# A change to a kernel

A Trainium2 kernel in Tile. Each change is traced through the code before it is run; then its result is given, and at the end why.

## The inputs

From the reference program:

~~~python
D_MODEL = 1024
BATCH = 1
SEQ = 512
DEPTH = 2
HY_WIDTH = D_MODEL // 4
HY_GROUPS = 4
ATT_WIDTH = D_MODEL // 2
ATT_HEADS = 4
ATT_HEAD_DIM = ATT_WIDTH // (2 * ATT_HEADS)
POOL_WINDOWS = (2, 4, 8, 16)
POOL_WIDTH = D_MODEL - HY_WIDTH - ATT_WIDTH
POOL_GROUP = POOL_WIDTH // len(POOL_WINDOWS)
IN_WIDTH = 3 * HY_WIDTH + 3 * ATT_WIDTH + POOL_WIDTH
ROPE_THETA = 500000.0
ROPE_DIM = ATT_HEAD_DIM // 4
Q_BLOCK = 128
HY_EMB = 33
HY_BANDS = (HY_EMB - 1) // 2
HY_FILTER_HIDDEN = 64
HY_DECAY_TARGET = 1e-2
HY_FAST_DECAY = 0.3
HY_SLOW_DECAY = 1.5
HY_SHIFT = 0.0
N_GROUPS = 4
EXPERTS_PER_GROUP = 4
N_EXPERTS = N_GROUPS * EXPERTS_PER_GROUP
TOP_K_IN_GROUP = 2
D_EXPERT = 256
PLE_DIM = 256
LN_EPS = 1e-5
RMS_EPS = 1e-5
DN_ALPHA = (2 * DEPTH) ** 0.25
DN_BETA = (8 * DEPTH) ** -0.25
kernel_name = 'hybrid_hyena_diffattn_pool_hmoe_encoder'
~~~

The reference program's inputs, by name, type and shape:

~~~text
x: float32 [1, 512, 1024]
p: float32 [2, 1, 512, 256]
ln0_g: float32 [1024]
ln0_b: float32 [1024]
w_in: float32 [2, 1024, 2560]
hy_conv_w: float32 [2, 3, 768]
hy_conv_b: float32 [2, 768]
hy_fw1: float32 [2, 33, 64]
hy_fb1: float32 [2, 64]
hy_freq1: float32 [2, 64]
hy_fw2: float32 [2, 64, 64]
hy_fb2: float32 [2, 64]
hy_freq2: float32 [2, 64]
hy_fw3: float32 [2, 64, 512]
hy_bias: float32 [2, 256]
att_lq1: float32 [2, 64]
att_lk1: float32 [2, 64]
att_lq2: float32 [2, 64]
att_lk2: float32 [2, 64]
att_subln_g: float32 [2, 128]
pool_w: float32 [2, 4, 64, 64]
pool_b: float32 [2, 4, 64]
pool_scale: float32 [2, 256]
w_out: float32 [2, 1024, 1024]
ln1_g: float32 [2, 1024]
ln1_b: float32 [2, 1024]
moe_wgc: float32 [2, 1024, 4]
moe_bgc: float32 [2, 4]
moe_wgf: float32 [2, 1024, 16]
moe_bgf: float32 [2, 16]
moe_w1: float32 [2, 16, 1024, 256]
moe_w3: float32 [2, 16, 1024, 256]
moe_w2: float32 [2, 16, 256, 1024]
ple_wg: float32 [2, 1024, 1024]
ple_bg: float32 [2, 1024]
ple_wp: float32 [2, 256, 1024]
ln2_g: float32 [2, 1024]
ln2_b: float32 [2, 1024]
~~~

## The kernel

This version passes the check below. Parts that the changes do not touch are left out, as marked.

~~~python
import contextlib
import math
import numpy as np
import concourse.bass as bass
import concourse.tile as tile
from concourse import mybir
F32 = mybir.dt.float32
F32R = mybir.dt.float32r
BF16 = mybir.dt.bfloat16
I32 = mybir.dt.int32
AF = mybir.ActivationFunctionType
OP = mybir.AluOpType
AX = mybir.AxisListType
PSUM = bass.MemoryType.PSUM
DRAM = bass.MemoryType.DRAM
D = 1024
S = 512
NT = 4
DEPTH = 2
IN_W = 2560
NE = 16
ALPHA = (2 * DEPTH) ** 0.25
LN_EPS = 1e-5
RMS_EPS = 1e-5
MAGIC = 12582912.0
TWO_PI_HI = 6.28125
TWO_PI_LO = 2.0 * math.pi - 6.28125
C_ID = 0
C_TRI = 128
C_ALT = 256
C_COS = 520
C_SIN = 584
C_DESC = 648
C_PINV = 652
C_PW = 684
C_ROW = 686
C_IOTA = 690
C_N = 818
VEC = [
# ... lines 40 to 42 left out
VOFF = {}
# ... lines 44 to 47 left out
NVEC = _o
# ... lines 49 to 57 left out
    ang = np.concatenate([ang, ang], -1).astype(np.float64)
    cos = np.cos(ang).astype(f4)
    sin = np.sin(ang).astype(f4)
    sin[:, :8] *= -1
    c[:, C_COS:C_COS + 64] = cos.reshape(4, 128, 16).transpose(1, 0, 2).reshape(128, 64)
    c[:, C_SIN:C_SIN + 64] = sin.reshape(4, 128, 16).transpose(1, 0, 2).reshape(128, 64)
    c[:, C_DESC:C_DESC + 4] = 4.0 - np.arange(4)
    for ct in range(2):
        for half in range(2):
            w = 2 << (2 * ct + half)
            pos = np.concatenate([np.arange(8), np.arange(S - 8, S)])
            lo = np.clip(pos - w // 2, 0, S - 1)
            hi = np.clip(pos + w // 2 - 1, 0, S - 1)
            c[half * 64:half * 64 + 64, C_PINV + ct * 16:C_PINV + ct * 16 + 16] = 1.0 / (hi - lo + 1)
            c[half * 64:half * 64 + 64, C_PW + ct] = 1.0 / w
    c[:, C_ROW:C_ROW + 4] = np.arange(4) * 128 + np.arange(128)[:, None] - S
    c[:, C_IOTA:C_IOTA + 128] = np.arange(128)
    out["cst"] = c
    n = np.arange(256)[:, None].astype(np.float64)
    j = np.arange(256)[None, :].astype(np.float64)
    th = 2 * np.pi / 1024
    tf = np.zeros((2, 256, 512), np.float64)
    tf[0, :, :256] = np.cos(th * (2 * j) * (n + 0.5))
    tf[0, :, 256:] = np.sin(th * (2 * j + 1) * (n + 0.5))
    tf[1, :, :256] = np.sin(th * (2 * j + 2) * (n + 0.5))
    tf[1, :, 256:] = np.cos(th * (2 * j + 1) * (n + 0.5))
    out["tabf"] = tf.astype(f4)
    m = np.arange(258)[None, :].astype(np.int64)
    q = np.arange(256)[:, None].astype(np.int64)
    ti = np.zeros((2, 512, 258), np.float64)
    ti[0, :256] = np.cos(th * ((2 * q * m) % 1024))
    ti[0, 256:] = np.sin(th * (((2 * q + 1) * m) % 1024))
    ti[1, :256] = np.sin(th * ((2 * q * m) % 1024))
    ti[1, 256:] = np.cos(th * (((2 * q + 1) * m) % 1024))
    ti[1, :, 256:] = 0.0
    ti[0, :, 257:] = 0.0
    out["tabi"] = ti.astype(f4)
    t = np.linspace(0.0, 1.0, S, dtype=f4)[:, None]
    wpos = (f4(2.0 * math.pi) * np.arange(S, dtype=f4)[:, None] / f4(S)).astype(f4)
    bands = np.linspace(1e-4, 15, 16, dtype=f4)[None, :]
    a = (wpos * bands).astype(f4).astype(np.float64)
    z = np.concatenate([t, np.cos(a).astype(f4), -np.sin(a).astype(f4)], -1)
    zp = np.concatenate([z, np.zeros((1, 33), f4)], 0)
    order = np.concatenate([np.arange(0, 257), [512], np.arange(511, 255, -1), [512, 512]])
    out["zt"] = np.ascontiguousarray(zp[order].T.astype(f4))
    deltas = np.linspace(math.log(1e-2) / 1.5, math.log(1e-2) / 0.3, 256, dtype=f4)[None, :]
    win = np.exp((-t * np.abs(deltas)).astype(f4).astype(np.float64)).astype(f4)
    winp = np.concatenate([win, np.zeros((1, 256), f4)], 0)
    i = np.arange(256)
    w4 = np.stack([np.concatenate([winp[i], winp[i + 1]], -1),
                   np.concatenate([winp[511 - i], winp[512 - i]], -1)])
    out["win"] = np.ascontiguousarray(w4.astype(f4))
    return out
SLOT = 1056
HALF = 544
def _view(t, shape):
    if len(shape) == 2:
        return t
    letters = "abcdef"[:len(shape) - 1]
    return t.rearrange(f"p ({' '.join(letters)}) -> p {' '.join(letters)}", **dict(zip(letters, shape[1:])))
def flat(t):
    n = len(t.shape) - 1
    if n == 1:
        return t
    letters = " ".join("abcdef"[:n])
    return t.rearrange(f"p {letters} -> p ({letters})")
class Trunk:
    NSLOT = 33
    NHALF = 7
    FSTEPS = (1, 1), (1, 2), (1, 4), (1, 5)
    P_A = 6, 3
    H = 1, 4, 2, 1
    WAIT = [0] * 8
    W = [[3, 3, 1.5, 1.5, 3, 1.5, 1, 1]] * 4
    N = 5, 2, 2, 1
    R = 6,
    E_END = 13
    PLE_AT = 8
    P_END = 5, 3
    P_LN = 16, 2
    P_MOE = 14, 3
    def __init__(self, ctx, tc, A, C, out, dbg=None):
        self.ctx, self.tc, self.nc = ctx, tc, tc.nc
        self.A, self.C, self.out, self.dbg = A, C, out, dbg or {}
        pool = lambda name, bufs=1, **kw: ctx.enter_context(tc.tile_pool(name=name, bufs=bufs, **kw))
        self.cp = pool("const")
        self.pp = pool("ps", 8, space=PSUM)
        self.big = pool("big", 2)
        self.slots = pool("slots")
        self.xp = pool("xe", 2)
        self.sm = pool("small", 2)
        self.dp = pool("dram", space=DRAM)
        self.units, self.pos, self.nraw, self.nsplit = [], 0, 0, 0
        self.raws, self.parts, self.pwp, self.kxs, self.ple1, self.sums = {}, {}, {}, {}, {}, {}
        self.ahead_raw, self.ahead_split = 4, 2
        self.cur, self.credit, self.stop, self.fresh, self.last = None, 0.0, 0, False, None
    def s4(self, shape, name, dt=F32):
        n = int(np.prod(shape[1:]))
        return _view(self.slots.tile([128, n], dt, name=name, tag="s4", bufs=self.NSLOT,
                                     padded_shape=[128, SLOT]), shape)
    def s2(self, shape, name, dt=F32):
        n = int(np.prod(shape[1:]))
        return _view(self.slots.tile([128, n], dt, name=name, tag="s2", bufs=self.NHALF,
                                     padded_shape=[128, HALF * 4 // mybir.dt.size(dt)]), shape)
    def ps(self, name):
        return self.pp.tile([128, 512], F32, name=name, tag="bank")
    def dump(self, name, ap):
        if name in self.dbg:
            self.nc.gpsimd.dma_start(self.dbg[name], ap)
    def mm3(self, ps, a, b, start, stop):
        mm = self.nc.tensor.matmul
        mm(ps, a[0], b[0], start=start, stop=False)
        mm(ps, a[0], b[1], start=False, stop=False)
        mm(ps, a[1], b[0], start=False, stop=stop)
    def split(self, hi, lo, src):
        self.nc.scalar.copy(hi, src)
        self.nc.vector.tensor_sub(lo, src, hi.bitcast(F32))
    def add(self, srcs, shape, emit):
        self.units.append((srcs, shape, emit))
    def pump(self, upto_raw, upto_split):
        nc = self.nc
        while self.nraw <= min(upto_raw, len(self.units) - 1):
            srcs, shape, _ = self.units[self.nraw]
            raw = self.s4([128] + shape, "raw")
            for view, src in srcs:
                nc.sync.dma_start(view(raw), src)
            self.raws[self.nraw] = raw
            self.nraw += 1
        while self.nsplit <= min(upto_split, self.nraw - 1):
            _, shape, _ = self.units[self.nsplit]
            raw = self.raws.pop(self.nsplit)
            hi, lo = self.s4([128] + shape, "whi", F32R), self.s4([128] + shape, "wlo", F32R)
            self.split(flat(hi), flat(lo), flat(raw))
            self.parts[self.nsplit] = (hi, lo)
            self.nsplit += 1
    def fill(self, n=1):
        for _ in range(n):
            while self.pos < len(self.units) and not self.work(None):
                pass
        self.credit = 0.0
    def fill_us(self, us):
        self.credit += us
        while self.credit > 0 and self.pos < self.stop:
            self.work(1)
    def work(self, pieces):
        p = self.pos
        if self.cur is None:
            self.pump(p, p)
            self.cur = self.units[p][2](self.parts.pop(p))
            self.fresh = True
        done = 0
        for us in self.cur:
            done += 1
            self.credit -= us
            if self.fresh and us:
                self.fresh = False
                self.pump(p + self.ahead_raw, p + self.ahead_split)
            if done == pieces:
                return done
        self.cur = None
        self.pos += 1
        return done
    def row_bcast(self, src, n):
        return bass.AP(tensor=src.tensor, offset=src.offset, ap=[[0, 128], [1, n]])
    def gain(self, g, b):
        out = []
        for src in (g, b):
            t = self.s4([128, 1024], "gain")
            self.nc.sync.dma_start(t, self.row_bcast(src, 1024))
            out.append(t)
        return out
    def rsqrt(self, out, x, scale, eps, n):
        nc = self.nc
        xh = self.sm.tile([128, n], F32, name="rs_x", tag=f"rsx{n}")
        nc.vector.tensor_scalar(xh, x, -0.5 * scale, -0.5 * eps, op0=OP.mult, op1=OP.add)
        half = self.sm.tile([128, n], I32, name="rs_h", tag=f"rsh{n}")
        nc.vector.tensor_scalar(half, xh.bitcast(I32), 1, None, op0=OP.logical_shift_right)
        y = self.sm.tile([128, n], I32, name="rs_y", tag=f"rsy{n}")
        nc.vector.tensor_scalar(y, half, -1.0, 1597463007.0 + 1073741824.0 - 4194304.0, op0=OP.mult, op1=OP.add)
        y = y.bitcast(F32)
        t = self.sm.tile([128, n], F32, name="rs_t", tag=f"rst{n}")
        for step in range(3):
            dst = out if step == 2 else y
            if n == 1:
                nc.vector.scalar_tensor_tensor(t, y, y, xh, op0=OP.mult, op1=OP.mult)
            else:
                nc.vector.tensor_mul(t, y, y)
                nc.vector.tensor_mul(t, t, xh)
            nc.vector.scalar_tensor_tensor(dst, t, 1.5, y, op0=OP.add, op1=OP.mult)
    def behind(self):
        return self.tc.issue_after(self.last) if self.last is not None else contextlib.nullcontext()
    def ln(self, x, y, gb, sums=None, eps=LN_EPS):
        nc = self.nc
        rs = self.sm.tile([128, 1], F32, name="lnrs")
        if sums is None:
            st = self.sm.tile([128, 2, 6], F32, name="bnst")
            nc.vector.bn_stats(st[:, 0], x[:, 0:512])
            nc.vector.bn_stats(st[:, 1], x[:, 512:1024])
            mv = self.sm.tile([128, 2], F32, name="bnmv")
            nc.vector.bn_aggr(mv, st)
            mean, var, scale = mv[:, 0:1], mv[:, 1:2], 1.0
        else:
            mean, var, scale = sums
        nc.vector.scalar_tensor_tensor(y, x, mean, gb[0], op0=OP.subtract, op1=OP.mult)
        self.rsqrt(rs, var, scale, eps, 1)
        self.last = nc.vector.scalar_tensor_tensor(y, y, rs, gb[1], op0=OP.mult, op1=OP.add).ins
    def moments(self, x, sums):
        nc = self.nc
        mean = self.sm.tile([128, 1], F32, name="lnmean", bufs=4)
        neg = self.sm.tile([128, 1], F32, name="lnneg", bufs=4)
        nc.vector.tensor_scalar(neg, sums[:, 0:1], sums[:, 1:2], -1.0 / 1024, op0=OP.add, op1=OP.mult)
        var = self.sm.tile([128, 1], F32, name="lnvar", bufs=4)
        nc.scalar.activation(self.s2([128, 1024], "lnsq", BF16), x, AF.Square, bias=neg, accum_out=var)
        nc.vector.tensor_scalar(mean, neg, -1.0, None, op0=OP.mult)
        return mean, var, 1.0 / 1024
    def transpose_hl(self, src, hi, lo):
        nc = self.nc
        for half in range(2):
            ps = self.ps("tr")
            for k in range(4):
                c = (half * 4 + k) * 128
                nc.tensor.transpose(ps[:, k * 128:(k + 1) * 128], src[:, c:c + 128], self.ident)
            ks = slice(half * 4, half * 4 + 4)
            self.split(hi[:, ks], lo[:, ks], ps.rearrange("p (k n) -> p k n", k=4))
    def stream_tile(self, h, hT, t):
        ts = slice(t * 128, (t + 1) * 128)
        self.transpose_hl(h, hT[0][:, :, ts], hT[1][:, :, ts])
    def new_hT(self):
        return [self.big.tile([128, 8, 512], F32R, name=f"hT{x}", tag="big") for x in range(2)]
    def setup(self):
# ... lines 288 to 294 left out
        self.ones = self.cp.tile([128, 128], F32, name="ones")
        nc.vector.memset(self.ones, 1.0)
        self.tri_b = self.cp.tile([128, 128], BF16, name="tri_b")
        nc.vector.tensor_copy(self.tri_b, cst[:, C_TRI:C_TRI + 128])
        self.ones_b = self.cp.tile([128, 128], BF16, name="ones_b")
        nc.vector.memset(self.ones_b, 1.0)
    def setup_late(self):
# ... lines 302 to 309 left out
        self.vec = self.cp.tile([128, NVEC], F32, name="vec")
        nc.vector.tensor_copy(self.vec, ps[:, :NVEC])
        self.pw = self.cp.tile([128, DEPTH * 2, 128], F32, name="pw")
# ... lines 313 to 319 left out
        for _ in range(2):
            x = self.xp.tile([128, 1024], F32, name="xe", tag="xe")
            nc.vector.memset(x, 0.0)
    def lam(self):
# ... lines 324 to 331 left out
        s = self.sm.tile([128, 2, 2], F32, name="lam_s")
        nc.vector.tensor_reduce(s, lq[:, :, :, 0], axis=AX.X, op=OP.add)
        nc.scalar.activation(s, s, AF.Exp)
        self.nlam = self.cp.tile([128, DEPTH], F32, name="nlam")
# ... lines 336 to 339 left out
    def lam_init(i):
        return 0.8 - 0.6 * math.exp(-0.3 * i)
    def v(self, name, row):
        o = VOFF[name] + row
        return self.vec[:, o:o + 1]
    def filter_hidden(self):
        nc, A = self.nc, self.A
        NP = 516
# ... lines 348 to 359 left out
        for step in (1, 2):
            fr, fb = self.v(f"hy_freq{step}", 0), self.v(f"hy_fb{step}", 0)
            bias = self.sm.tile([128, 1], F32, name="fbias")
            nc.vector.tensor_mul(bias, fr, fb)
            arg = self.hdn
            for h in range(2):
                ps = self.ps("fh")
                hs = slice(h * (NP // 2), (h + 1) * (NP // 2))
                nc.tensor.matmul(ps[:, :NP // 2], w[:k], x[:k, hs], start=True, stop=True)
                if step == 2 and h == 0:
                    arg = self.s2([128, NP], "farg")
                nc.scalar.activation(arg[:, hs], ps[:, :NP // 2], AF.Identity, scale=fr, bias=bias)
# ... lines 372 to 380 left out
    def load_forward(self):
        self.tabf = []
        for b in range(2):
            t = self.s4([128, 2, 512], "tabf")
            self.nc.sync.dma_start(t, self.C["tabf"][b].rearrange("(n p) f -> p n f", p=128))
            self.tabf.append(t)
    def load_inverse(self):
        self.tabi = []
        for b in range(2):
            t = self.s4([128, 4, 258], "tabi")
            self.nc.sync.dma_start(t, self.C["tabi"][b].rearrange("(n p) f -> p n f", p=128))
            self.tabi.append(t)
    def filters(self, i):
# ... lines 394 to 419 left out
        for ct in range(2):
            cs = slice(ct * 128, ct * 128 + 128)
            sq = self.sm.tile([128, 2], F32, name="ksum")
            ed = self.sm.tile([128, 2], F32, name="kend")
# ... lines 424 to 436 left out
            tot = self.sm.tile([128, 1], F32, name="ktot")
            nc.vector.tensor_add(tot, sq[:, 0:1], sq[:, 1:2])
            rs = self.sm.tile([128, 1], F32, name="krs")
# ... lines 440 to 453 left out
    def add_proj_t(self, i, col, evac):
        w = self.A["w_in"][i]
        st = {}
        def emit(q):
            def f(wp):
                if q == 0:
                    st["ps"] = [self.ps("pj") for _ in range(2)]
                for k in range(4):
                    for c in range(2):
                        self.mm3(st["ps"][c], [x[:, k, c * 128:(c + 1) * 128] for x in wp],
                                 [x[:, q * 4 + k] for x in self.hT], q == 0 and k == 0, q == 1 and k == 3)
                    if q == 1 and k == 3:
                        for c in range(2):
                            evac(c, st["ps"][c])
                    yield 1.28
            return f
# ... lines 470 to 475 left out
        def evac(c, ps):
            if c == 0:
                st["o"] = self.hx[part] = self.s4([128, 2, 512], f"hx{part}")
            ct = part * 2 + c
            w = [self.v("hy_conv_w", i * 18 + r * 6 + ct) for r in range(3)]
            o = st["o"][:, c]
            nc.scalar.activation(o, ps, AF.Identity, scale=w[1], bias=self.v("hy_conv_b", i * 6 + ct))
            nc.vector.scalar_tensor_tensor(o[:, 1:], ps[:, :511], w[0], o[:, 1:], op0=OP.mult, op1=OP.add)
            nc.vector.scalar_tensor_tensor(o[:, :511], ps[:, 1:], w[2], o[:, :511], op0=OP.mult, op1=OP.add)
        self.add_proj_t(i, part * 256, evac)
    def hyena_conv(self, i, ct):
# ... lines 487 to 517 left out
        y512 = self.sm.tile([128, 1], F32, name="y512")
# ... lines 519 to 542 left out
    def new_y(self, tile_no, src):
        y = self.s4([128, 2, 512], "YT", F32R)
        self.split(y[:, 0], y[:, 1], src)
        self.YT[tile_no] = y
    def add_pool(self, i):
        def evac(c, ps):
            PD = 16
            u = self.s2([128, 512 + 2 * PD], "pu")
            self.nc.vector.memset(u[:, :PD], 0.0)
            self.nc.vector.memset(u[:, PD + 512:], 0.0)
            self.nc.scalar.copy(u[:, PD:PD + 512], ps)
            self.pu[c] = u
        self.add_proj_t(i, 2304, evac)
    def pool_mix(self, i, c):
        nc = self.nc
        PD = 16
        W = 512 + 2 * PD
# ... lines 560 to 563 left out
        for step in range(1, 2 * c + 2):
            nlo, nhi = lo + r, hi - r
            nxt = self.s2([128, W], "pwin")
            last = step == 2 * c + 1
            p0 = 64 if last else 0
            nc.vector.tensor_add(nxt[p0:, nlo:nhi], win[p0:, nlo - r:nhi - r], win[p0:, nlo + r:nhi + r])
            if last:
# ... lines 571 to 583 left out
        bs = self.sm.tile([128, 1], F32, name="pbs")
# ... lines 585 to 590 left out
    def add_head(self, i, j, before=None):
        w = self.A["w_in"][i]
        st = {"w": []}
        def mms(ps, t, q, wp):
            for k in range(2):
                self.mm3(ps[:, :384], [x[:, q * 2 + k, t * 128:(t + 1) * 128] for x in self.hT],
                         [x[:, k] for x in wp], q == 0 and k == 0, q == 3 and k == 1)
        def emit(q):
            def f(wp):
                st["w"].append(wp)
                if before is not None:
                    if q < 3:
                        yield 0.01
                        return
                    self.new_u()
                    before(0)
                    for t in range(NT):
                        self.stream_tile(self.h[t], self.hT, t)
                        if t + 1 < NT:
                            before(t + 1)
                        ps = self.ps("pj")
                        for n, x in enumerate(st["w"]):
                            mms(ps, t, n, x)
                        self.head_evac(t, ps)
                        yield 15.36 if t == NT - 1 else 0
                    return
                if q == 0:
                    st["ps"] = [self.ps("pj") for _ in range(NT)]
                if q == 3:
                    self.new_u()
                for t in range(NT):
                    mms(st["ps"][t], t, q, wp)
                    if q == 3:
                        self.head_evac(t, st["ps"][t])
                    yield 0.96
            return f
        for q in range(4):
            srcs = [((lambda r, s=s: r[:, :, s * 128:(s + 1) * 128]),
                     w[q * 256:(q + 1) * 256, 768 + s * 512 + j * 128:768 + s * 512 + (j + 1) * 128]
                     .rearrange("(k p) n -> p k n", p=128)) for s in range(3)]
            self.add(srcs, [2, 384], emit(q))
    def new_u(self):
        self.uqk = self.s4([128, NT, 4, 64], "uqk")
        self.uv = self.s2([128, NT, 128], "uv")
    def head_evac(self, t, ps):
        self.nc.scalar.copy(flat(self.uqk[:, t]), ps[:, 0:256])
        self.nc.scalar.copy(self.uv[:, t], ps[:, 256:384])
# ... lines 638 to 673 left out
    def attention(self, i, j):
# ... lines 675 to 677 left out
        def scores(t):
            ts = slice(t * 128, (t + 1) * 128)
            mx = self.sm.tile([128, 2], F32, name="mx")
            sm = self.sm.tile([128, 2], F32, name="smx")
# ... lines 682 to 689 left out
            rs = self.sm.tile([128, 2], F32, name="rsm")
# ... lines 691 to 694 left out
        def transposes(t):
            if t % 2 == 0:
                st["aT"] = [self.s4([128, NT, 256], "aT", F32R) for _ in range(2)]
            p = st.pop(t)
            pt = self.ps("at")
            for k in range(NT):
                nc.tensor.transpose(pt[:, k * 128:(k + 1) * 128], p[:, 0, k * 128:(k + 1) * 128], self.ident)
            hs = slice((t % 2) * 128, (t % 2) * 128 + 128)
            self.split(st["aT"][0][:, :, hs], st["aT"][1][:, :, hs], pt.rearrange("p (k n) -> p k n", k=NT))
        def values(half):
            if half == 0:
                st["o"] = self.ps("ov")
            o = st["o"][:, half * 256:(half + 1) * 256]
            for k in range(NT):
                self.mm3(o, [vh[:, x, k] for x in range(2)], [x[:, k] for x in st["aT"]], k == 0, k == NT - 1)
        W = self.WAIT
# ... lines 711 to 727 left out
        g = self.sm.tile([128, 1], F32, name="sg")
# ... lines 729 to 731 left out
        if j == 3:
            y = self.s4([128, 2, 512], "YT", F32R)
            nc.scalar.activation(y[:, 0], o, AF.Copy, scale=g)
            nc.vector.scalar_tensor_tensor(y[:, 1], o, g, y[:, 0].bitcast(F32), op0=OP.mult, op1=OP.subtract)
        else:
            og = self.s2([128, 512], "og")
            nc.scalar.activation(og, o, AF.Copy, scale=g)
# ... lines 739 to 742 left out
        rs = self.sm.tile([128, NT], F32, name="ors")
# ... lines 744 to 756 left out
    def add_mix(self, i, rows, c, first):
# ... lines 758 to 762 left out
        def emit(n):
            def f(wp):
                if n == 0:
                    st["ps"] = [self.ps("mo") for _ in range(NT)]
                last = n == len(parts) - 1
                for t in range(NT):
                    for k, r in enumerate(parts[n]):
                        y = self.YT[r]
                        self.mm3(st["ps"][t], [y[:, x, t * 128:(t + 1) * 128] for x in range(2)],
                                 [x[:, k] for x in wp], n == 0 and k == 0, last and k == len(parts[n]) - 1)
                    if last:
                        nc.vector.scalar_tensor_tensor(self.h[t][:, cs], self.h[t][:, cs], ALPHA if first else 1.0,
                                                       st["ps"][t], op0=OP.mult, op1=OP.add)
                    yield 0.64 * len(parts[n])
            return f
# ... lines 778 to 780 left out
    def add_last_mix(self, i):
        def emit(wp):
            self.wlast = wp
            yield 0.01
        self.add([(lambda r: r, self.A["w_out"][i][640:768])], [1024], emit)
    def last_mix(self, t):
        y = self.YT[5][0]
        self.lm[t] = [self.ps("mo") for _ in range(2)]
        for c in range(2):
            self.mm3(self.lm[t][c], [y[:, x, t * 128:(t + 1) * 128] for x in range(2)],
                     [x[:, c * 512:(c + 1) * 512] for x in self.wlast], True, True)
    def last_sum(self, t):
        h, rs = self.h[t], self.YT[5][1]
        sums = self.sm.tile([128, 2], F32, name="lnsum", bufs=4)
        with self.behind():
            for c in range(2):
                cs = slice(c * 512, (c + 1) * 512)
                self.nc.vector.scalar_tensor_tensor(h[:, cs], self.lm[t][c], rs[:, t:t + 1], h[:, cs], op0=OP.mult,
                                                    op1=OP.add, accum_out=sums[:, c:c + 1])
            self.sums[t] = self.moments(h, sums)
    def norm1(self, i, t):
        h = self.h[t]
        self.ln(h, h, self.gb, self.sums.pop(t))
        self.nc.gpsimd.dma_start(self.hd[t * 128:(t + 1) * 128], h)
        self.nc.gpsimd.dma_start(self.yd[t * 128:(t + 1) * 128, 512:], h[:, 512:])
        self.dump(f"h1_{i}_{t}", h)
    def gate_weights(self, i):
        nc, A = self.nc, self.A
        raw = self.sm.tile([128, 8, 20], F32, name="gwr", bufs=1)
        nc.sync.dma_start(raw[:, :, 0:4], A["moe_wgc"][i].rearrange("(k p) n -> p k n", p=128))
        nc.sync.dma_start(raw[:, :, 4:20], A["moe_wgf"][i].rearrange("(k p) n -> p k n", p=128))
        gb = self.sm.tile([128, 20], F32, name="gb", bufs=1)
        for src, a, n in ((A["moe_bgc"][i], 0, 4), (A["moe_bgf"][i], 4, 16)):
            nc.sync.dma_start(gb[:, a:a + n], self.row_bcast(src, n))
        gw = self.sm.tile([128, 2, 8, 20], F32R, name="gwhl", bufs=1)
        self.split(gw[:, 0], gw[:, 1], raw)
        self.gate = gw, gb
    def logits(self, half):
# ... lines 819 to 824 left out
        ls = self.sm.tile([128, 256], F32, name="lgs", bufs=1)
# ... lines 826 to 830 left out
    def rt(self, shape, name, dt=F32):
        return self.sm.tile(shape, dt, name="rt_" + name, bufs=1)
    def route(self, i):
# ... lines 834 to 844 left out
        def first_max(x, m, name):
            red(m, x)
            o = rt(B4, name)
            nc.vector.tensor_tensor(o, x, bc(m), op=OP.is_equal)
            nc.vector.tensor_mul(o, o, desc)
            f = rt([128, NT], name + "f")
            red(f, o)
            nc.vector.tensor_tensor(o, o, bc(f), op=OP.is_equal)
            return o
# ... lines 854 to 865 left out
        sg = rt([128, NT], "sg")
# ... lines 867 to 872 left out
        M = rt([128, 2, NT, 4, 4], "M")
# ... lines 874 to 876 left out
        M = self.M = M.rearrange("p k t g j -> p k t (g j)")
# ... lines 878 to 886 left out
        MM = rt([128, 2, NT, 16], "MM")
# ... lines 888 to 911 left out
    def one_hots(self, blk, rt):
        nc = self.nc
        rank = self.rank
        if blk:
            rank = rt([128, 2, NT], "rankb")
            nc.vector.tensor_scalar(rank, self.rank, -128.0 * blk, None, op0=OP.add)
        hot = self.s4([128, 2, NT, 128], "hot", F32R)
        for k in range(2):
            nc.vector.tensor_tensor(hot[:, k], self.iota[:, None, :].to_broadcast([128, NT, 128]),
                                    rank[:, k, :, None].to_broadcast([128, NT, 128]), op=OP.is_equal)
        return hot
    def placed(self, hot, values):
        tb = self.ps("tb")
        for k in range(2):
            for t in range(NT):
                self.nc.tensor.matmul(tb[:, 0:16], hot[:, k, t], values[:, k, t], start=(k == 0 and t == 0),
                                      stop=(k == 1 and t == NT - 1))
        return tb[:, 0:16]
    def row_table(self, blk, hot, rt):
        tok = rt([128, 16], f"tok{blk}", I32)
        tb = self.placed(hot, self.MV)
        self.nc.vector.tensor_scalar(tok, tb, float(S), None, op0=OP.add)
        if blk == 0:
            self.own = rt([128, NT], "own")
            self.nc.vector.scalar_tensor_tensor(self.own, self.cst[:, C_DESC:C_DESC + 4], 128.0,
                                                tb[:, NE - 1:NE].to_broadcast([128, NT]), op0=OP.mult, op1=OP.add)
        return tok
    def gate_table(self, blk, hot, rt):
        gate = rt([128, 16], f"gate{blk}")
        self.nc.vector.tensor_copy(gate, self.placed(hot.bitcast(F32), self.MW))
        return gate
    def ple_prep(self, i):
        nc = self.nc
        p = self.s4([128, NT, 256], "p")
        nc.sync.dma_start(p, self.A["p"][i, 0].rearrange("(t p) d -> p t d", p=128))
        self.pT = [self.s4([128, 2, 512], "pT", F32R) for _ in range(2)]
        for k in range(2):
            ps = self.ps("ppt")
            for t in range(NT):
                nc.tensor.transpose(ps[:, t * 128:(t + 1) * 128], p[:, t, k * 128:(k + 1) * 128], self.ident)
            hp = self.s2([128, 512], "hp")
            nc.scalar.activation(hp, ps, AF.Copy, scale=0.5 / ALPHA)
            self.split(self.pT[0][:, k], self.pT[1][:, k], hp)
    def add_pwp(self, i, c):
        cs = slice(c * 512, (c + 1) * 512)
        def emit(wp):
            self.pwp[c] = [self.s4([128, 2, 512], "pwp") for _ in range(2)]
            for t in range(NT):
                ps = self.ps("pw")
                for k in range(2):
                    self.mm3(ps, [x[:, k, t * 128:(t + 1) * 128] for x in self.pT], [x[:, k] for x in wp],
                             k == 0, k == 1)
                self.nc.scalar.copy(self.pwp[c][t // 2][:, t % 2], ps)
                yield 1.28
        self.add([(lambda r: r, self.A["ple_wp"][i][:, cs].rearrange("(k p) n -> p k n", p=128))], [2, 512], emit)
    def ple_tile(self, t, c, ps, o):
        nc = self.nc
        cs = slice(c * 512, (c + 1) * 512)
        nc.vector.tensor_add(o, ps, self.bg[:, cs])
        nc.scalar.activation(o, o, AF.Tanh, scale=0.5)
        nc.vector.scalar_tensor_tensor(o, o, 1.0, self.pwp[c][t // 2][:, t % 2], op0=OP.add, op1=OP.mult)
    def ple_mms(self, ps, t, q, wp):
        for k in range(2):
            self.mm3(ps, [x[:, q * 2 + k, t * 128:(t + 1) * 128] for x in self.hT],
                     [x[:, k] for x in wp], q == 0 and k == 0, q == 3 and k == 1)
    def add_ple(self, i, c):
        nc = self.nc
        cs = slice(c * 512, (c + 1) * 512)
        st = {}
        def evac(t, ps):
            if c == 0:
                o = self.s2([128, 512], "sig")
                self.ple_tile(t, 0, ps, o)
                h = self.h[t][:, cs]
                nc.vector.tensor_add(h, h, o)
                nc.gpsimd.dma_start(self.yd[t * 128:(t + 1) * 128, cs], h)
            else:
                if t % 2 == 0:
                    self.ple1[t // 2] = self.s4([128, 2, 512], "ple1")
                self.ple_tile(t, 1, ps, self.ple1[t // 2][:, t % 2])
        def emit(q):
            def f(wp):
                if q == 0:
                    st["ps"] = [self.ps("pl") for _ in range(NT)]
                for t in range(NT):
                    self.ple_mms(st["ps"][t], t, q, wp)
                    if q == 3:
                        evac(t, st["ps"][t])
                    yield 1.28
            return f
        for q in range(4):
            src = self.A["ple_wg"][i][q * 256:(q + 1) * 256, cs].rearrange("(k p) n -> p k n", p=128)
            self.add([(lambda r: r, src)], [2, 512], emit(q))
    def gather(self, tok):
        x = self.xp.tile([128, 1024], F32, name="xe", tag="xe")
        self.nc.gpsimd.indirect_dma_start(
            out=x, out_offset=None, in_=self.hd[:, :],
            in_offset=bass.IndirectOffsetOnAxis(ap=tok, axis=0), bounds_check=S - 1, oob_is_err=False)
        return x
    def scatter(self, y, row):
        self.nc.gpsimd.indirect_dma_start(
            out=self.yd[:, :], out_offset=bass.IndirectOffsetOnAxis(ap=row, axis=0),
            in_=y, in_offset=None, bounds_check=S - 1, oob_is_err=False, compute_op=OP.add)
    def add_expert_in(self, i, e):
        nc, A = self.nc, self.A
        st = {}
        def emit(q):
            def f(wp):
                if q == 0:
                    st["ps"] = self.ps("e1")
                for k in range(2):
                    self.mm3(st["ps"], [x[:, q * 2 + k] for x in self.xT[e]], [x[:, k] for x in wp],
                             q == 0 and k == 0, q == 3 and k == 1)
                if q == 3:
                    a = self.s2([128, 256], "act")
                    nc.scalar.activation(a, st["ps"][:, 0:256], AF.Silu)
                    nc.vector.tensor_mul(a, st["ps"][:, 256:512], a)
                    self.act[e] = a
                    del self.xT[e]
                yield 1.28
            return f
        for q in range(4):
            srcs = [((lambda r, s=s: r[:, :, s * 256:(s + 1) * 256]),
                     A[("moe_w1", "moe_w3")[s]][i, e, q * 256:(q + 1) * 256].rearrange("(k p) n -> p k n", p=128))
                    for s in range(2)]
            self.add(srcs, [2, 512], emit(q))
    def expert_act(self, e):
        nc = self.nc
        a = self.act.pop(e)
        pt = self.ps("e2")
        for k in range(2):
            nc.tensor.transpose(pt[:, k * 128:(k + 1) * 128], a[:, k * 128:(k + 1) * 128], self.ident)
        aT = self.s2([128, 2, 256], "actT", F32R)
        self.split(aT[:, 0], aT[:, 1], pt[:, 0:256])
        self.actT[e] = aT
    def add_expert_out(self, i, e):
        nc = self.nc
        st = {}
        def emit(k):
            def f(wp):
                aT = self.actT[e]
                if k == 0:
                    st["ps"] = [self.ps("e3") for _ in range(2)]
                for c in range(2):
                    self.mm3(st["ps"][c], [aT[:, x, k * 128:(k + 1) * 128] for x in range(2)],
                             [x[:, c * 512:(c + 1) * 512] for x in wp], k == 0, k == 1)
                if k == 1 and e == NE - 1:
                    self.yl = [self.s4([128, 1024], "yl", F32R) for _ in range(2)]
                    g = self.gates[:, e:e + 1]
                    for c in range(2):
                        hi, lo = (x[:, c * 512:(c + 1) * 512] for x in self.yl)
                        nc.scalar.activation(hi, st["ps"][c], AF.Copy, scale=g)
                        nc.vector.scalar_tensor_tensor(lo, st["ps"][c], g, hi.bitcast(F32), op0=OP.mult,
                                                       op1=OP.subtract)
                    del self.actT[e]
                elif k == 1:
                    y = self.s4([128, 1024], "ye")
                    for c in range(2):
                        nc.scalar.activation(y[:, c * 512:(c + 1) * 512], st["ps"][c], AF.Copy,
                                             scale=self.gates[:, e:e + 1])
                    self.scatter(y, self.rows[:, e:e + 1])
                    del self.actT[e]
                yield 1.28
            return f
        for k in range(2):
            self.add([(lambda r: r, self.A["moe_w2"][i, e, k * 128:(k + 1) * 128])], [1024], emit(k))
    def expert_x(self, e):
        hi, lo = (self.s4([128, 8, 128], "xT", F32R) for _ in range(2))
        self.transpose_hl(self.xe.pop(e), hi, lo)
        self.xT[e] = (hi, lo)
    def overflow(self, i):
        nc, tc = self.nc, self.tc
        cnt = self.cnt
        small = lambda shape, name, dt=F32: self.sm.tile(shape, dt, name="ov_" + name, bufs=1)
        most = nc.values_load(cnt[0:1, 16:17], min_val=0, max_val=S)
        with tc.If(most > 128):
            tabs = []
            for blk in (1, 2, 3):
                hot = self.one_hots(blk, small)
                tabs.append((self.row_table(blk, hot, small), self.gate_table(blk, hot, small)))
            with tc.For_i(0, NE) as e:
                n = nc.values_load(cnt[0:1, bass.ds(e, 1)], min_val=0, max_val=S)
                for blk in (1, 2, 3):
                    with tc.If(n > 128 * blk):
                        self.overflow_block(i, e, tabs[blk - 1])
    def overflow_block(self, i, e, tab):
        nc, A = self.nc, self.A
        idx = self.sm.tile([128, 1], I32, name="ov_idx", bufs=1)
        nc.vector.tensor_copy(idx, tab[0][:, bass.ds(e, 1)])
        gate = self.sm.tile([128, 1], F32, name="ov_g", bufs=1)
        nc.vector.tensor_copy(gate, tab[1][:, bass.ds(e, 1)])
        x = self.gather(idx)
        xT = self.s4([128, 1024], "oxT")
        for half in range(2):
            pt = self.ps("ot")
            for k in range(4):
                c = (half * 4 + k) * 128
                nc.tensor.transpose(pt[:, k * 128:(k + 1) * 128], x[:, c:c + 128], self.ident)
            nc.scalar.copy(xT[:, half * 512:(half + 1) * 512], pt)
        ps = self.ps("oh")
        for k in range(8):
            w = self.s2([128, 512], "ow")
            for s, nm in enumerate(("moe_w1", "moe_w3")):
                nc.sync.dma_start(w[:, s * 256:(s + 1) * 256],
                                  A[nm][i][bass.ds(e, 1), k * 128:(k + 1) * 128].rearrange("o p n -> p (o n)"))
            nc.tensor.matmul(ps, xT[:, k * 128:(k + 1) * 128], w, start=(k == 0), stop=(k == 7))
        a = self.s2([128, 256], "oact")
        nc.scalar.activation(a, ps[:, 0:256], AF.Silu)
        nc.vector.tensor_mul(a, ps[:, 256:512], a)
        p3 = self.ps("oa")
        for k in range(2):
            nc.tensor.transpose(p3[:, k * 128:(k + 1) * 128], a[:, k * 128:(k + 1) * 128], self.ident)
        aT = self.s2([128, 256], "oaT")
        nc.scalar.copy(aT, p3[:, 0:256])
        y = xT
        for c in range(2):
            po = self.ps("oy")
            for k in range(2):
                w = self.s2([128, 512], "ow2")
                nc.sync.dma_start(w, A["moe_w2"][i][bass.ds(e, 1), k * 128:(k + 1) * 128, c * 512:(c + 1) * 512]
                                  .rearrange("o p n -> p (o n)"))
                nc.tensor.matmul(po, aT[:, k * 128:(k + 1) * 128], w, start=(k == 0), stop=(k == 1))
            nc.scalar.activation(y[:, c * 512:(c + 1) * 512], po, AF.Copy, scale=gate)
        self.scatter(y, idx)
    def load_stream(self):
        nc = self.nc
        for t in range(NT):
            self.h[t] = self.s4([128, 1024], "h")
            nc.gpsimd.dma_start(self.h[t], self.yd[t * 128:(t + 1) * 128])
        self.hotT = self.s2([128, NT, 128], "hotT", F32R)
        nc.vector.tensor_tensor(self.hotT, self.iota[:, None, :].to_broadcast([128, NT, 128]),
                                self.own[:, :, None].to_broadcast([128, NT, 128]), op=OP.is_equal)
    def add_second(self):
        for t in range(NT):
            h = self.h[t][:, 512:]
            self.nc.vector.tensor_add(h, h, self.ple1[t // 2][:, t % 2])
    def tail_sum(self, t):
        nc = self.nc
        h = self.h[t]
        sums = self.sm.tile([128, 2], F32, name="lnsum", bufs=4)
        with self.behind():
            for c in range(2):
                cs = slice(c * 512, (c + 1) * 512)
                ps = self.ps("el")
                for x in range(2):
                    nc.tensor.matmul(ps, self.hotT[:, t], self.yl[x][:, cs], start=(x == 0), stop=(x == 1))
                nc.vector.scalar_tensor_tensor(h[:, cs], h[:, cs], 1.0, ps, op0=OP.mult, op1=OP.add,
                                               accum_out=sums[:, c:c + 1])
            self.sums[t] = self.moments(h, sums)
    def finish(self, i, t):
        if t == 0:
            self.last = None
            self.tail_sum(0)
        if t + 1 < NT:
            self.tail_sum(t + 1)
        self.ln(self.h[t], self.h[t], self.gb, self.sums.pop(t), LN_EPS / ALPHA ** 2)
        self.dump(f"h2_{i}_{t}", self.h[t])
    def plan(self, i):
        m = self.marks = getattr(self, "marks", {})
        here = lambda name: m.__setitem__((i, name), len(self.units))
        self.add_head(i, 0, before=lambda t: self.start_norm(i, t))
        self.add_hyena(i, 2)
        self.add_hyena(i, 1)
        self.add_hyena(i, 0)
        self.add_pool(i)
        here("pool")
        self.add_head(i, 1)
        here("head1")
        self.add_mix(i, (0, 1, 6, 7), 0, True)
        self.add_head(i, 2)
        here("head2")
        self.add_mix(i, (0, 1, 6, 7), 1, True)
        self.add_head(i, 3)
        here("head3")
        for c in range(2):
            self.add_mix(i, (2, 3, 4), c, False)
        here("mix")
        self.add_last_mix(i)
        here("last")
        self.add_pwp(i, 0)
        self.add_pwp(i, 1)
        here("pwp")
        self.add_ple(i, 0)
        here("ple")
        for e in range(NE):
            if e == NE - 1:
                self.add_expert_out(i, e - 1)
            self.add_expert_in(i, e)
            if 0 < e < NE - 1:
                self.add_expert_out(i, e - 1)
            if e == self.PLE_AT:
                self.add_ple(i, 1)
        self.add_expert_out(i, NE - 1)
    def start_norm(self, i, t):
        if i == 0:
            with self.behind():
                self.ln(self.h[t], self.h[t], self.gb)
            self.dump(f"h0_{t}", self.h[t])
        else:
            self.finish(i - 1, t)
    def fill_to(self, i, name):
        while self.pos < self.marks[i, name]:
            self.fill(1)
    def layer(self, i):
        nc, A = self.nc, self.A
        self.YT, self.hx, self.pu, self.lm = {}, {}, {}, {}
        self.stop = self.marks[i, "mix"]
        self.fill(4)
        self.ahead_raw, self.ahead_split = self.P_A
        self.last = None
        if i == 0:
            self.setup_late()
            fh = self.filter_hidden()
            next(fh)
            self.fill(2)
            next(fh)
            self.load_forward()
            self.fill(2)
            f = self.filters(0)
            next(f)
            next(f)
            self.fill(1)
            next(f)
            next(f)
            self.lam()
        else:
            self.fill(2)
            self.load_forward()
            self.fill(3)
        v = self.hx[2]
        nc.vector.tensor_mul(v, v, self.hx[1])
        conv = [self.hyena_conv(i, c) for c in range(2)]
        self.load_inverse()
        self.gate_weights(i)
        each = lambda: [next(c, None) for c in conv]
        each()
        self.fill(1)
        self.head_post()
        each()
        self.fill_us(self.H[0])
        each()
        self.fill_us(self.H[1])
        self.head_transpose()
        self.fill_us(self.H[2])
        each()
        self.fill_us(self.H[3])
        each()
        self.fill_to(i, "pool")
        pools = [self.pool_mix(i, c) for c in range(2)]
        extra = {(0, 1): pools[0], (0, 2): pools[0], (0, 4): pools[1], (0, 5): pools[1]}
        if i + 1 < DEPTH:
            f = self.filters(i + 1)
            extra.update({k: f for k in self.FSTEPS})
        heads = [self.attention(i, j) for j in range(4)]
        next(heads[0])
        for j in range(4):
            for n in range(1, 9):
                self.fill_us(self.W[j][n - 1])
                if n == 6 and j < 3:
                    self.fill_to(i, f"head{j + 1}")
                    self.head_post()
                next(heads[j], None)
                if (j, n) in extra:
                    next(extra[j, n], None)
                if n == 6 and j < 3:
                    self.head_transpose()
                if n == 7 and j < 3:
                    next(heads[j + 1])
                if (j, n) == (2, 3):
                    self.ple_prep(i)
        self.ahead_raw, self.ahead_split = self.P_LN
        self.fill_to(i, "last")
        self.stop = self.marks[i, "pwp"]
        self.gb = self.gain(A["ln1_g"][i], A["ln1_b"][i])
        self.bg = self.s4([128, 1024], "bg")
        nc.sync.dma_start(self.bg, self.row_bcast(A["ple_bg"][i], 1024))
        self.lps = self.ps("lg")
        self.last = None
        for t in range(2):
            self.last_mix(t)
            self.last_sum(t)
        self.norm1(i, 0)
        for t in range(NT):
            self.fill_us(self.N[t])
            if t + 2 < NT:
                self.last_mix(t + 2)
            self.stream_tile(self.h[t], self.hT, t)
            if t + 2 < NT:
                self.last_sum(t + 2)
            if t + 1 < NT:
                self.norm1(i, t + 1)
            if t % 2:
                self.logits(t // 2)
        self.fill_to(i, "pwp")
        self.stop = self.marks[i, "ple"]
        r = self.route(i)
        next(r)
        self.fill_us(self.R[0])
        for _ in r:
            pass
        self.xe, self.xT, self.act, self.actT = {}, {}, {}, {}
        self.ahead_raw, self.ahead_split = self.P_MOE
        for e in range(2):
            self.xe[e] = self.gather(self.rows[:, e:e + 1])
        self.fill_to(i, "ple")
        self.expert_x(0)
        for e in range(NE):
            if e == NE - 1:
                self.fill(2)
                self.overflow(i)
                self.load_stream()
            self.fill(2)
            if e + 2 < NE:
                self.xe[e + 2] = self.gather(self.rows[:, e + 2:e + 3])
            if e == self.E_END:
                self.gb = self.gain(A["ln2_g"][i], A["ln2_b"][i])
                self.ahead_raw, self.ahead_split = self.P_END
            if e + 1 < NE:
                self.expert_x(e + 1)
            self.fill(2)
            if 0 < e < NE - 1:
                self.fill(2)
            self.expert_act(e)
            if e == self.PLE_AT:
                self.fill(4)
        self.add_second()
        self.fill(2)
    def build(self):
        nc, A = self.nc, self.A
        for i in range(DEPTH):
            self.plan(i)
        self.h = []
        for t in range(NT):
            x = self.s4([128, 1024], "h")
            nc.sync.dma_start(x, A["x"][0, t * 128:(t + 1) * 128])
            self.h.append(x)
            if t == 0:
                self.cst = self.cp.tile([128, C_N], F32, name="cst")
                nc.sync.dma_start(self.cst, self.C["cst"])
                self.gb = self.gain(A["ln0_g"], A["ln0_b"])
                self.pump(0, -1)
        self.setup()
        self.hT = self.new_hT()
        self.hd = self.dp.tile([S, 1024], F32, name="hd")
        self.yd = self.dp.tile([S, 1024], F32, name="yd")
        for i in range(DEPTH):
            self.layer(i)
        for t in range(NT):
            self.finish(DEPTH - 1, t)
            nc.sync.dma_start(self.out[0, t * 128:(t + 1) * 128], self.h[t])
def trunk_kernel(tc, args, consts, out, dbg=None):
    from contextlib import ExitStack
    with ExitStack() as ctx:
        k = Trunk(ctx, tc, args, consts, out, dbg)
        k.build()
_INS = ['x', 'p', 'ln0_g', 'ln0_b', 'w_in', 'hy_conv_w', 'hy_conv_b', 'hy_fw1', 'hy_fb1', 'hy_freq1',
        'hy_fw2', 'hy_fb2', 'hy_freq2', 'hy_fw3', 'hy_bias', 'att_lq1', 'att_lk1', 'att_lq2', 'att_lk2',
        'att_subln_g', 'pool_w', 'pool_b', 'pool_scale', 'w_out', 'ln1_g', 'ln1_b', 'moe_wgc', 'moe_bgc',
        'moe_wgf', 'moe_bgf', 'moe_w1', 'moe_w3', 'moe_w2', 'ple_wg', 'ple_bg', 'ple_wp', 'ln2_g', 'ln2_b']
def kernel(**inputs):
    import concourse.bacc as _bacc
    from concourse.bass_utils import run_bass_kernel_spmd as _run
    nc = _bacc.Bacc("TRN2", target_bir_lowering=False, num_devices=1)
    arrays, args, cons = {}, {}, {}
    for name in _INS:
        a = np.ascontiguousarray(inputs[name])
        arrays[f"in_{name}_dram"] = a
        args[name] = nc.dram_tensor(f"in_{name}_dram", a.shape, mybir.dt.from_np(a.dtype), kind="ExternalInput").ap()
    for name, a in constants().items():
        arrays[f"c_{name}_dram"] = a
        cons[name] = nc.dram_tensor(f"c_{name}_dram", a.shape, mybir.dt.from_np(a.dtype), kind="ExternalInput").ap()
    out = nc.dram_tensor("out_0_dram", (1, S, D), F32, kind="ExternalOutput").ap()
    with tile.TileContext(nc) as tc:
        trunk_kernel(tc, args, cons, out)
    r = _run(nc, [arrays], core_ids=[0])
    return r.results[0]["out_0_dram"]
~~~

## The check

Each version is built for the chip and then run in the instruction-level simulator with its race detector on. The run must end, and the outputs must be finite and agree with the reference within bounds. A version can fail by a data race, a semaphore race, a deadlock, NaN or inf, wrong values, a read of memory that it has not written, or a refusal by the build. The simulator fills memory that was never written with NaN and refuses most reads of bytes that still belong to an earlier tile. Tile gives a tile its slot at its first write; tiles of one tag take their slots in the order in which the code first writes them, while other ready work may be reordered; a deadlock over slots is found when the kernel is built.

## Change 1, to the kernel above

~~~diff
--- before.py
+++ after.py
@@ -135,7 +135,7 @@
     PLE_AT = 8
     P_END = 5, 3
     P_LN = 16, 2
-    P_MOE = 14, 3
+    P_MOE = 13, 3
     def __init__(self, ctx, tc, A, C, out, dbg=None):
         self.ctx, self.tc, self.nc = ctx, tc, tc.nc
         self.A, self.C, self.out, self.dbg = A, C, out, dbg or {}
@@ -1002,8 +1002,9 @@
         for q in range(4):
             src = self.A["ple_wg"][i][q * 256:(q + 1) * 256, cs].rearrange("(k p) n -> p k n", p=128)
             self.add([(lambda r: r, src)], [2, 512], emit(q))
-    def gather(self, tok):
-        x = self.xp.tile([128, 1024], F32, name="xe", tag="xe")
+    def gather(self, tok, x=None):
+        if x is None:
+            x = self.xp.tile([128, 1024], F32, name="xe", tag="xe")
         self.nc.gpsimd.indirect_dma_start(
             out=x, out_offset=None, in_=self.hd[:, :],
             in_offset=bass.IndirectOffsetOnAxis(ap=tok, axis=0), bounds_check=S - 1, oob_is_err=False)
@@ -1100,7 +1101,9 @@
         nc.vector.tensor_copy(idx, tab[0][:, bass.ds(e, 1)])
         gate = self.sm.tile([128, 1], F32, name="ov_g", bufs=1)
         nc.vector.tensor_copy(gate, tab[1][:, bass.ds(e, 1)])
-        x = self.gather(idx)
+        x = self.s4([128, 1024], "ox")
+        nc.vector.memset(x, 0.0)
+        self.gather(idx, x)
         xT = self.s4([128, 1024], "oxT")
         for half in range(2):
             pt = self.ps("ot")
@@ -1318,7 +1321,6 @@
         for e in range(NE):
             if e == NE - 1:
                 self.fill(2)
-                self.overflow(i)
                 self.load_stream()
             self.fill(2)
             if e + 2 < NE:
@@ -1333,9 +1335,11 @@
                 self.fill(2)
             self.expert_act(e)
             if e == self.PLE_AT:
+                self.overflow(i)
                 self.fill(4)
+        self.fill(1)
         self.add_second()
-        self.fill(2)
+        self.fill(1)
     def build(self):
         nc, A = self.nc, self.A
         for i in range(DEPTH):
~~~

### Trace

1. The diff, hunk by hunk.
 - `P_MOE` goes from `14, 3` to `13, 3`: the raw look-ahead of weight units in the expert phase, tag `s4`.
 - `gather` takes an optional destination `x`; without it, a tile of tag `xe` as before.
 - `overflow_block` gathers into a new `s4` tile `ox`, zeroed first on VectorE, instead of a tile of `xe`.
 - In `layer`, `self.overflow(i)` leaves the place before `load_stream`.
 - It is called after `expert_act(8)`, before the `fill(4)` of the second PLE half.
 - The closing `add_second(); fill(2)` becomes `fill(1); add_second(); fill(1)`.

2. `P_MOE`. `pump(p + ahead_raw, p + ahead_split)` runs once per unit. After unit p is done, units p+1..p+3 hold hi and lo (6 slots) and p+4..p+13 hold a raw (10 slots): 16, against 17 before. No index depends on it. Pressure falls by one slot.

3. `gather`. The calls in `layer` pass one argument, so `x is None` holds and `xe` is allocated as before. With `x` given, `out=x` is a `[128, 1024]` F32 tile: `s4` calls `_view`, which returns `t` itself for a two-entry shape. 1024 elements fit `padded_shape=[128, SLOT]` with SLOT 1056. The operand is legal for the indirect DMA, issued from gpsimd as before.

4. Who writes the bytes of `ox` before the transposes read them? `bounds_check=S - 1, oob_is_err=False` skips rows whose index is out of range. For `xe` the skipped rows hold finite leftovers, starting from the memsets in `setup_late`. For `ox` the line `nc.vector.memset(x, 0.0)` covers all 128 × 1024 elements, so each row is either gathered or zero. The memset and the DMA overlap on one tracked tile, so Tile puts a wait between VectorE and the gpsimd DMA. The transposes follow the DMA by the same tracking. A zero row yields Silu(0)·0 = 0, and its scatter index is out of range as well, so it writes nothing.

5. Position of the moved call. Does the unit count agree? `plan` adds, for e=8, in(8) 4 units, out(7) 2, then `add_ple(i, 1)` 4. The loop at e=8 does `fill(2)`, `fill(2)`, then the `0 < e < NE - 1` `fill(2)`: exactly in(8) and out(7). `expert_act(8)` pops `act[8]`, written by in(8). The overflow then stands at a unit boundary, with no accumulation group of out(8) or PLE open: their `st["ps"]` banks are taken at the first piece of a later unit. The eight PSUM banks are therefore not held by a consumer that comes after the branch.

6. Inputs of `overflow` at e=8. `self.cnt`, `self.rank`, `self.iota`, `self.MV` and `self.MW` come from setup or `route`. The body of `route` is partly left out, but it is run to the end by `for _ in r` before any expert, and the first gather already uses `self.rows`. The call only moves earlier within the same layer, after `route(i)` and before `route(i+1)`. `self.hd` was written by `norm1` for all four t.

7. DRAM order on `yd`. The scatter in the branch accumulates, and the Trainium skill warns that an accumulating DMA reads its destination and writes later, with nothing holding the bytes between. Which accesses surround it? Before: the column writes of `norm1` (512:) and of `add_ple` c=0 (0:512, finished by `fill_to(i, "ple")`), and the scatters of experts 0..7. After: the scatters of experts 8..14, then the `load_stream` reads. All go through the one DRAM tile `self.yd`, so Tile orders each overlapping pair by completion, as it already does between successive expert scatters. PLE c=1 writes `ple1`, not `yd`. No later plain write overwrites the overflow rows.

8. Does the sum stay the same? Each overflow row is added once, the block-0 rows of experts 0..14 once, expert 15's block 0 through `yl` and `hotT`. `load_stream` at e=15 comes after `fill(2)`, which is out(14), so its scatter is in too. Only the order of float additions differs.

9. Slots of `s4` at the branch, e=8. Look-ahead 16; `bg` 1, still read by PLE c=1; `pwp[1]` 2; `xT[9]` 2 from `expert_x(9)`. The four old `h` tiles have no later reader: `load_stream` replaces them. That is 21, plus whatever the next layer's filters hold, which is in a left-out body. The branch adds one `hot` at a time, then `ox` and `oxT`: 23. Would this exceed what passes already? Before the change, inside out(7) at e=8: current unit 2, look-ahead 17, `bg` 1, `pwp[1]` 2, `xT[9]` 2, `ye` 1 makes 25, with the same filter tiles alive. PLE c=1 also adds `ple1`. The new point lies below a point that already fits 33.

10. `s2` and `xe` at the branch. `actT[8]` holds one of the seven `s2` slots, where the old place held none. In the block `ow`, `oact`, `oaT`, `ow2` need at most two together, so three in all. Whether filter results sit in `s2` is not printed, so the total cannot be formed, but growth is one. On `xe`, `xe[10]` holds one of two slots, and the overflow no longer takes any.

11. Small tiles. `ov_idx`, `ov_g`, `ov_tok*` and `ov_gate*` have `bufs=1` and are used only in the branch, which comes once per layer. Their names and writers are unchanged. More weight loads on the sync queue are in flight at the branch; their tiles have their own slots and Tile's waits.

12. The tail. Out(15) has two units: k=0 takes two banks and starts, k=1 stops and writes `yl`. `fill(1)` before `add_second` runs k=0, `fill(1)` after runs k=1. `expert_act(15)` has filled `actT[15]`. `add_second` adds `ple1` to `h[t][:, 512:]`, written by `load_stream`; neither touches k=0's banks. `ple1` lives one unit longer: h 4, `gb` 2, `ple1` 2, current 2, look-ahead 6 + 2 under `P_END` 5, 3, so 18. During in(15) the passing code held these and `xT[15]` 2 besides. Total `fill` count is still two, so the next layer starts at its own unit 0.

13. Weighing. No access loses its order, no name is read before it is written, and slot demand at the new place stays under an existing peak as far as printed lines show. The riskiest new access is the transposes' read of `ox` rows that the gather skips; `nc.vector.memset(x, 0.0)` closes it. The residual doubt is slots held by the unseen filter code. The forecast is a pass.

Verdict before the run: it passes the check (chance of passing: 85 in 100).

### Result

The version deadlocked.

~~~text
DeadlockException: Deadlock detected!
Tile sg_7741 (needed by I-7742, InstTensorScalarPtr from kernel.py::729) is waiting for a slot of tag 'sg' (without tag= or offset=, a tile's tag is its name) of pool 'small' (bufs=2); all of that tag's slots are held by sg_6867, sg_7297.
Tile xe_5066 (needed by I-5069, InstDMACopy from kernel.py::1008) is waiting for a slot of tag 'xe' (without tag= or offset=, a tile's tag is its name) of pool 'xe' (bufs=2); all of that tag's slots are held by xe_4326, xe_4952.
Tile ow_4560 (needed by I-4428, BassTileConditionalBlock from kernel.py::1088) is waiting for a slot of tag 's2' of pool 'slots' (bufs=7); only 1 of that tag's slots is held (by actT_4411), but this control-flow block can't start until as many are free as its body uses.
If the tiles on a line above must be live at the same time, raise bufs= for their tag or give some of them another tag.
  line 1388, in kernel: with tile.TileContext(nc) as tc:
~~~

## Trying a fix

The third tile line is the root: the block at line 1088, `with tc.If(most > 128):`, needs all seven `s2` slots free, since it waits with only `actT_4411` held. The body writes eight `ow` tiles per overflow block. The moved `self.overflow(i)` follows `expert_act(8)`, whose `actT[8]` is last read in out(8), four PLE units and in(9) later. Those matmuls take `bank` tiles first written after the block's, so neither side can move. The `xe` and `sg` lines are later work, probably stuck behind the block. The old place followed out(14), with no activation live. Elsewhere in(e) precedes out(e-1), so some activation is always live after the first expert. A repair must finish out(8) before the branch; moving its two units ahead of PLE keeps the early call.

~~~diff
--- before.py
+++ after.py
@@ -1201,7 +1201,8 @@
                 self.add_expert_out(i, e - 1)
             self.add_expert_in(i, e)
-            if 0 < e < NE - 1:
+            if 0 < e < NE - 1 and e != self.PLE_AT + 1:
                 self.add_expert_out(i, e - 1)
             if e == self.PLE_AT:
+                self.add_expert_out(i, e)
                 self.add_ple(i, 1)
         self.add_expert_out(i, NE - 1)
@@ -1332,8 +1333,9 @@
                 self.expert_x(e + 1)
             self.fill(2)
-            if 0 < e < NE - 1:
+            if 0 < e < NE - 1 and e != self.PLE_AT + 1:
                 self.fill(2)
             self.expert_act(e)
             if e == self.PLE_AT:
+                self.fill(2)
                 self.overflow(i)
                 self.fill(4)
~~~

Out(8) now reads `actT[8]` and deletes it before the branch, so all seven `s2` slots can be free. Plan and loop both move two units, and expert 9 skips them, so the counts agree. The remaining risk is `s4`: about 21 slots plus unseen filter tiles are live, and the body needs several of the other 12, `ox` among them. If the block counts its tiles without reuse, a second deadlock could appear. A pass is likelier. Chance of passing: 76 in 100.

The patched version passed the check.

The pass confirms that the branch can start once out(8) has released `actT[8]`, and that `s4` suffices with `ox`; it does not show by what margin. The version was not run on a chip. The patch cures the fault for the check and keeps the early call. It gives up the four PLE units and in(9) that stood between `expert_act(8)` and out(8). The text of the try says that a repair "must finish out(8) before the branch". That is too strict: the message also offers another tag for one side, for instance for `actT`, which was not tried here. With `PLE_AT` at 14, `plan` would add out(14) twice.

## Why change 1 failed

The deciding rule comes from the message: a control-flow block "can't start until as many are free as its body uses". A tile live across the block keeps its slot throughout, and with a body that uses every slot of the tag even one such tile that the body itself does not use is too many. Before the change, `plan` put out(14) ahead of in(15), and `layer` ran `self.fill(2)` directly before `self.overflow(i)`, so no expert activation was live there.

On a chip. The build stops while the instructions are being ordered, so no program exists and nothing reaches a chip.

The trace in hindsight. Step 10 went wrong. It noted that "`actT[8]` holds one of the seven `s2` slots, where the old place held none", then counted "need at most two together, so three in all". It assumed, unchecked, that slots are handed out inside the block one tile at a time as in straight code. It never asked who frees `actT[8]`, although step 5 had counted only in(8) and out(7) before the new place, which leaves out(8) still to come.

The printed code pointed there: the special case `if e == NE - 1` in `plan` and the `self.fill(2)` before the old call kept activations out of `s2` at the branch.

Step 9 rests on the same assumption: it counts one `hot`, `ox` and `oxT`, while the body writes three of each, so its comparison with an earlier peak proves nothing about starting the block. The message does not report `s4`, and the patched version passed with those tiles in place. Step 13 inherits the assumption where it says that slot demand "stays under an existing peak".

To carry over. When a conditional block is moved, list every tile live across its new place under the tags its body allocates, and check that their last readers come before the block or that enough slots remain beside them: as the message puts it, the block "can't start until as many are free as its body uses", which here was every `s2` slot.
